# A change to a kernel

A Trainium2 kernel in raw Bass. Each change is traced through the code before it is run; then its result is given, and at the end why.

## The inputs

From the reference program:

~~~python
D_MODEL = 1024
BATCH = 1
SEQ = 512
DEPTH = 1
D_CONV = D_MODEL
CONV_K = 3
HEAD_DIM = 64
N_HEADS = D_MODEL // HEAD_DIM
N_KV_HEADS = 4
GROUP = N_HEADS // N_KV_HEADS
D_ATTN = N_HEADS * HEAD_DIM
D_KV = N_KV_HEADS * HEAD_DIM
WINDOW = 128
BLOCK = 128
ROPE_THETA = 10000.0
D_FF = 2816
N_MOD = 9
EPS = 1e-6
ADA_INIT = 0.5
NEG_INF = -1e30
IN_SPLITS = [D_CONV, D_CONV, D_CONV, D_ATTN, D_KV, D_KV, D_MODEL, D_MODEL]
IN_OFFSETS = [int(o) for o in np.cumsum(IN_SPLITS)[:-1]]
D_IN = int(sum(IN_SPLITS))
MIX_WIDTH = D_MODEL
NSA_WIDTH = MIX_WIDTH // 2
NSA_HEAD_DIM = 64
NSA_HEADS = NSA_WIDTH // NSA_HEAD_DIM
NSA_KV_HEADS = 2
NSA_GROUP = NSA_HEADS // NSA_KV_HEADS
NSA_KV_WIDTH = NSA_KV_HEADS * NSA_HEAD_DIM
CMP_STRIDE = 16
CMP_BLOCK = 2 * CMP_STRIDE
CMP_HIDDEN = 4 * NSA_HEAD_DIM
SEL_BLOCK = 64
N_SELECT = 16
WINDOW_2 = 512
Q_BLOCK = 128
FORCED_SCORE = 1.0e4
MLSTM_WIDTH = MIX_WIDTH - NSA_WIDTH
MLSTM_HEADS = 4
MLSTM_V_DIM = MLSTM_WIDTH // MLSTM_HEADS
def setup_inputs(seed=0):
    out = dict(first_inputs(seed))
    for name, value in second_inputs(seed + 1).items():
        if name != "x":
            out[name + "_2"] = value
    return out
def setup_inputs(seed=0):
    import zlib
    import numpy as np
    out = dict(_drawn_inputs(seed))
    spreads = {}
    factors = {'g_ffn1': 4.738,
     'sinks': 8.0,
     'g_ffn2': 4.909,
     'cmp_pos_k_2': 52.788,
     'cmp_pos_v_2': 7.582,
     'conv_b_2': 6.631,
     'mlstm_norm_2': 3.897,
     'mix_norm_post_2': 3.607,
     'xattn_norm_pre_2': 4.443,
     'mem_norm_2': 2.742,
     'xattn_norm_post_2': 13.285,
     'ffn_norm_pre_2': 11.202,
     'ffn_norm_post_2': 22.535}
    for name, (base, spread) in spreads.items():
        noise = np.random.default_rng([zlib.crc32(name.encode()), seed]).standard_normal(out[name].shape)
        drawn = base * np.exp(spread * noise) if base else spread * noise
        out[name] = __import__('jax').numpy.asarray(drawn.astype(out[name].dtype))
    for name, factor in factors.items():
        out[name] = (out[name] * factor).astype(out[name].dtype)
    return out
~~~

## The kernel

This version passes the check below. Parts that the changes do not touch are left out, as marked.

~~~python
from contextlib import ExitStack
import numpy as np
import concourse.bass as bass
from concourse import mybir
F32 = mybir.dt.float32
F32R = mybir.dt.float32r
ALU = mybir.AluOpType
ACT = mybir.ActivationFunctionType
AX = mybir.AxisListType.X
P = 128
S = 512
D = 1024
# ... lines 13 to 17 left out
HD = 64
# ... lines 19 to 21 left out
BLOCK = P * DT * 2 * P
# ... lines 23 to 27 left out
AT, NB = {}, 0
for _name, _n in SECTIONS:
    AT[_name] = NB
# ... lines 31 to 44 left out
        ("conv", 24), ("mixpre", 8), ("mixpost", 8), ("xpre", 8), ("memn", 8), ("xpost", 8),
        ("fpre", 8), ("fpost", 8), ("conv2", 16), ("conv2b", 4), ("mlnorm", 4), ("pos_k", 16),
        ("pos_v", 16), ("sinks", 16), ("gate_bias", 2))
CAT, NCOL = {}, 0
# ... lines 49 to 55 stand in the diff
    KAT[_name] = NCONST
    NCONST += _n
NDIST = S + P
class Joined:
# ... lines 60 to 66 left out
        self.sem, self.names, self.given = sem, names, 0
# ... lines 68 to 74 left out
def build(nc, ten):
    ctx = ExitStack()
    with ctx:
        def sem(name):
            return ctx.enter_context(nc.semaphore(name))
        def alloc(stack, name, shape, dt=F32):
            return stack.enter_context(nc.sbuf_tensor(name, shape, dt))
        def sb(name, shape, dt=F32):
            return alloc(ctx, name, shape, dt)
        cols = sb("cols", [P, NCOL])
        mods = sb("mods", [P, 72])
        gains = sb("gains", [P, 5, DT])
        negsink = sb("negsink", [P, 16])
        halfnorm = sb("halfnorm", [P, 4])
        c_act = sb("c_act", [P, DT])
        eps, warm = sb("eps", [P, 1]), sb("warm", [P, 1])
        root, rinv = sb("root", [P, 2 * NT]), sb("rinv", [P, 2 * NT])
        twosum = sb("twosum", [P, 2 * NT])
        bsum, xgain2 = sb("bsum", [P, NT]), sb("xgain2", [P, 2, 2])
        gfinal2, fgain = sb("gfinal2", [P, 2, 2]), sb("fgain", [P, DT])
        with ExitStack() as s:
            t_hi3 = alloc(s, "t_hi3", [P, 3, 4, 256], F32R)
        x = sb("x", [P, DT, S])
# ... lines 98 to 106 left out
        act_hi, act_lo = sb("act_hi", [P, DT, S], F32R), sb("act_lo", [P, DT, S], F32R)
        raw = [sb(f"raw{k}", [P, DT, 256]) for k in range(2)]
        w_hi = [sb(f"w_hi{k}", [P, DT, 256], F32R) for k in range(2)]
        with ExitStack() as s:
            ada_slots += [alloc(s, f"ada_slot{b}", [P, 2, D]) for b in (4, 5)]
        w_lo = [sb(f"w_lo{k}", [P, DT, 256], F32R) for k in range(2)]
        normed_pair = sb("normed", [P, 2, S])
        normed = [normed_pair[:, k, :] for k in range(2)]
        with ExitStack() as s:
            k1_lo = alloc(s, "k1_lo", [P, 2, S], F32R)
        act32 = sb("act32", [P, 2, S])
# ... lines 118 to 121 left out
        square_pair = sb("square", [P, 2, S])
        square = [square_pair[:, k, :] for k in range(2)]
        sumsq = sb("sumsq", [P, S])
        with ExitStack() as s:
            alloc(s, "consts_hole", [P, KAT["tri"]])
            s_lo31 = alloc(s, "s_lo31", [P, 3, 4, P], F32R)
        with ExitStack() as s:
            alloc(s, "consts_hole2", [P, KAT["cos"]])
            sc0_tiles = alloc(s, "sc0", [P, NT, 2, HD])
            sc0 = [sc0_tiles[:, n] for n in range(NT)]
            vpad, pt0 = alloc(s, "vpad", [P, P]), alloc(s, "pt0", [P, P])
        consts = sb("consts", [P, NCONST])
        zeros = sb("zeros", [P, 256])
        ones = sb("ones", [P, P])
        w2 = sb("w2", [P, 2, 2, HD])
        quarter_sum = sb("quarter_sum", [P, 32])
        ada_part = [sb(f"ada_part{k}", [P, 32]) for k in range(2)]
        ps = ctx.enter_context(nc.psum_tensor("ps", [P, 8, S], F32))
# ... lines 140 to 146 stand in the diff
            relb = alloc(s, "relb", [97, 8, P])
            biasrow = [alloc(s, f"biasrow{h}", [P, NDIST]) for h in range(8)]
        with ExitStack() as s:
            hid_hi, hid_lo = alloc(s, "hid_hi", [P, 8, S], F32R), alloc(s, "hid_lo", [P, 8, S], F32R)
# ... lines 151 to 167 left out
            with ExitStack() as t:
                q1 = alloc(t, "q1", [P, 8, S])
                k1_hi = alloc(t, "k1_hi", [P, 2, S], F32R)
                v1 = alloc(t, "v1", [P, NT, 256])
                with ExitStack() as r:
                    sig = [alloc(r, f"sig{k}", [P, S]) for k in range(2)]
# ... lines 174 to 179 stand in the diff
        with ExitStack() as s:
            alloc(s, "hid_hi_hole3", [P, 8, S]), alloc(s, "hid_lo_hole3", [P, 8, S])
            with ExitStack() as t:
                act_full = alloc(t, "act_full", [P, DT, S])
# ... lines 184 to 203 left out
        gu = [normed_pair, act32]
        with ExitStack() as s:
# ... lines 206 to 216 left out
            with ExitStack() as t:
# ... lines 218 to 220 left out
                usum = square_pair
# ... lines 222 to 225 left out
            with ExitStack() as t:
# ... lines 227 to 232 left out
                sc2 = [normed_pair, act32, square_pair]
# ... lines 234 to 258 left out
        def const(name, n=None):
            width = dict(CONSTS)[name] if n is None else n
            return consts[:, KAT[name]:KAT[name] + width]
        ident = const("ident")
# ... lines 263 to 268 left out
        x_in, cols_in, consts_in, w2_in = sem("x_in"), sem("cols_in"), sem("consts_in"), sem("w2_in")
# ... lines 270 to 293 left out
        silu_ready, hid_ready = sem("silu_ready"), sem("hid_ready")
        early_used, early_hi, early_lo = sem("early_used"), sem("early_hi"), sem("early_lo")
        first_hi, second_quarter = sem("first_hi"), sem("second_quarter")
        relb_ready, brow_sum, brow_copied = sem("relb_ready"), sem("brow_sum"), sem("brow_copied")
        brow_out = sem("brow_out")
# ... lines 299 to 305 stand in the diff
        pt_ready, pv_done = sem("pt_ready"), sem("pv_done")
        out_hi, out_lo = sem("out_hi"), sem("out_lo")
        y_out = sem("y_out")
        tail_done, tail_used = sem("tail_done"), sem("tail_used")
        tail_square, tail_summed, tail_gained = sem("tail_square"), sem("tail_summed"), sem("tail_gained")
# ... lines 311 to 315 left out
        cp = Steps(sem("cmp_pe"), ["gateT", "swap", "hiddenT", "kcmp", "vcmp"])
# ... lines 317 to 412 left out
        def quad(k, row, column):
            bank = (2 * k, 2 * k + 1, 4 + 2 * k, 5 + 2 * k)[row]
            return ps[:, bank, HALF * column:HALF * column + HALF]
        def quad_row(k, row):
            bank = (2 * k, 2 * k + 1, 4 + 2 * k, 5 + 2 * k)[row]
# ... lines 418 to 444 left out
        def _(sp):
            def load(p, k, stored=None):
                at = 2 * p + k if stored is None else stored
                src = ten["weights"][bass.ds(at * BLOCK, BLOCK)]
                sp.dma_start(raw[k][:].rearrange("p t n -> p (t n)"),
                             src.rearrange("(p n) -> p n", p=P)).then_inc(raw_in[k], 16)
# ... lines 451 to 453 left out
            def load_ada(b, k):
                src = ten["ada"][bass.ds(b * BLOCK, BLOCK)]
                sp.dma_start(ada_raw[k][:].rearrange("p t n -> p (t n)"),
                             src.rearrange("(p n) -> p n", p=P)).then_inc(ada_in[k], 16)
# ... lines 458 to 470 left out
            sp.dma_start(ident, ten["consts"][:, 0:P]).then_inc(ident_in, 16)
# ... lines 472 to 483 left out
            sp.dma_start(consts[:, P:], ten["consts"][:, P:]).then_inc(consts_in, 16)
# ... lines 485 to 514 left out
        def _(pe):
            norms, halves = [0], [0]
            def mm(out, lhsT, rhs, start=True, stop=True):
                return nc.tensor.matmul(out, lhsT, rhs, start=start, stop=stop)
# ... lines 519 to 524 left out
            def first_block_fm(p, k, rounded, ready, offset=0):
# ... lines 526 to 528 left out
                for t in range(DT):
                    cuts = [slice(u * P, u * P + P) for u in range(2)]
                    pe.wait_ge(act32_ready, rounded + t + 1)
                    for u in range(2):
                        out = ps[:, 2 * k + u, :]
                        mm(out, w_hi[k][:, t, cuts[u]], act_hi[:, t, :], t == 0, False)
                        mm(out, w_lo[k][:, t, cuts[u]], act_hi[:, t, :], False, False)
                    pe.wait_ge(act_ready, ready + t + 1)
                    for u in range(2):
                        last = mm(ps[:, 2 * k + u, :], w_hi[k][:, t, cuts[u]], act_lo[:, t, :], False,
                                  t == DT - 1)
                last.then_inc(block_done, 1)
            def block_fm(p, k, sources, ready=None, tiles=DT, n=S, offset=0, between=None,
# ... lines 542 to 548 left out
                for t in range(tiles):
                    if first_half is not None and t == 4:
                        pe.wait_ge(split_lo, b + 1)
                    if between is not None and t == 2:
                        between()
# ... lines 554 to 563 left out
            def block_by_halves(b, offset):
                k = b % 2
                for t in range(DT):
# ... lines 567 to 571 left out
                    for u in range(2):
                        cut = slice(u * P, u * P + P)
                        out = ps[:, 2 * k + u, :]
                        mm(out, w_hi[k][:, t, cut], act_hi[:, t, :], t == 0, False)
                        mm(out, w_hi[k][:, t, cut], act_lo[:, t, :], False, False)
                        last = mm(out, w_lo[k][:, t, cut], act_hi[:, t, :], False, t == DT - 1)
                last.then_inc(block_done, 1)
            def seven_products(p, k, idx, offset):
# ... lines 580 to 584 left out
                w, s2, ahi, alo = (w_hi[k], w_lo[k]), (s_hi[k], s_lo[k]), act_hi, act_lo
# ... lines 586 to 630 left out
            def block_tm(p, k, hi, lo, tokens=NT, offset=0, between=None):
                b = 2 * p + k
                pe.wait_ge(split_lo, b + 1)
                pe.wait_ge(block_used, b + 1 - offset)
                for i in range(tokens):
                    if between is not None and i == tokens // 2:
                        between()
                    out = ps[:, 2 * k + i // 2, (i % 2) * 256:(i % 2) * 256 + 256]
                    cut = slice(i * P, i * P + P)
                    for t in range(DT):
                        mm(out, hi[:, t, cut], w_hi[k][:, t, :], t == 0, False)
                        mm(out, lo[:, t, cut], w_hi[k][:, t, :], False, False)
                        last = mm(out, hi[:, t, cut], w_lo[k][:, t, :], False, t == DT - 1)
                last.then_inc(block_done, 1)
# ... lines 645 to 786 left out
            def token_tail(b, tiles):
# ... lines 788 to 795 left out
                def sums(h, src, stop=False):
                    for i in range(2):
                        at = 2 * h + i
                        last = mm(ps[:, 4, at:at + 1], src[:, i * P:i * P + P], ones[:, 0:1], False, stop and i == 1)
                    return last
                def begin_sums(h):
                    mm(ps[:, 4, 2 * h:2 * h + 2], zeros[:, 0:P], ones[:, 0:2], True, False)
                    pe.wait_ge(tail_summed, h + 1)
                    sums(h, sumsq[:, token_half(h)])
                def half_rstd(h):
                    pe.wait_ge(rinv_ready, norms[0] + 1)
                    for i in range(2):
                        at = 2 * h + i
                        last = mm(tail_rstd(h)[:, i * P:i * P + P],
                                  rinv[:, at:at + 1].to_broadcast([P, P]), ident)
# ... lines 811 to 836 left out
            def ffn(idx, b0, act_base, offset=0, begin=None, paired=False, tail=False):
                src = [(act_hi, act_lo)] * 2
# ... lines 839 to 841 left out
                for third, n in enumerate(THIRDS):
                    s = (b0 + 12 * third) // 2
                    for first, end in gu_loops(n, ada):
                        if paired and third == 0:
                            two_blocks(b0, act_base, offset)
                            block_by_halves(b0 + 2, offset)
                            block_fm(s + 1, 1, src, offset=offset)
# ... lines 849 to 852 left out
                        if not paired and third == 0 and first == 0:
                            first_block_fm(s, 0, 8 * (2 * idx), act_base, offset)
                            block_fm(s, 1, src, offset=offset, first_half=2 if idx == 1 else None)
                            first = 1
                        if plain > first:
                            with pe.Fori(first, plain) as i:
                                for k in range(2):
                                    block_fm(s + i, k, src, offset=offset)
# ... lines 861 to 883 left out
            def attention(g0, g1, fill=None, behind=None, ahead=None):
                def part(r):
# ... lines 886 to 894 left out
                    if AT["mv"] <= b < AT["mv"] + 2:
# ... lines 896 to 898 left out
                        for t in range(4 * (c % 2), 4 * (c % 2) + 4):
                            mm(out, act_hi[:, t, cut], w_hi[k][:, t, :], t == 0, False)
                            mm(out, act_lo[:, t, cut], w_hi[k][:, t, :], False, False)
                            last = mm(out, act_hi[:, t, cut], w_lo[k][:, t, :], False, t == DT - 1)
                    else:
                        cut = slice(u * P, u * P + P)
                        out = ps[:, 7, :]
                        for t in (2 * c, 2 * c + 1):
                            mm(out, w_hi[k][:, t, cut], act_hi[:, t, :], t == 0, False)
                            mm(out, w_hi[k][:, t, cut], act_lo[:, t, :], False, False)
                            last = mm(out, w_lo[k][:, t, cut], act_hi[:, t, :], False, t == DT - 1)
# ... lines 910 to 943 left out
                def turn(g):
# ... lines 945 to 955 left out
                    if ph == "sparse" and br == 0:
                        nc.tensor.transpose(turned_both(g), sc(g).rearrange("p a n -> p (a n)"),
                                            ident).then_inc(turned, 1)
                        return
                    for a in range(2):
                        for k, w in key_tiles(g):
                            last = nc.tensor.transpose(turned_to(g, w, k + P)[:, a, k:],
                                                       sc(g)[:, a, k:k + w], ident)
# ... lines 964 to 1084 left out
            for i in range(NT):
                last = mm(ps[:, 5, i * P:i * P + P], rinv[:, i:i + 1].to_broadcast([P, P]), ident)
# ... lines 1087 to 1092 left out
            act = [(act_hi, act_lo)] * 2
# ... lines 1094 to 1096 left out
            with pe.Fori(1, 6) as i:
                for k in range(2):
                    block_fm(AT["conv"] // 2 + i, k, act)
            mix = [(act_hi, act_lo), (hid_hi, hid_lo)]
# ... lines 1101 to 1120 stand in the diff
            with pe.Fori(0, 2) as i:
                for k in range(2):
                    block_fm(AT["attnproj"] // 2 + i, k, [(hid_hi, hid_lo)] * 2)
            for q in range(3):
                block_fm(AT["out1"] // 2 + q // 2, q % 2, act, (act_ready, 16))
            last_block(AT["out1"] + 3, act_hi, act_lo)
# ... lines 1127 to 1132 left out
            for t in range(DT):
                mm(ps[:, 2, :], w_hi[1][:, t, 0:P], act_hi[:, t, :], t == 0, False)
                mm(ps[:, 2, :], w_hi[1][:, t, 0:P], act_lo[:, t, :], False, False)
                last = mm(ps[:, 2, :], w_lo[1][:, t, 0:P], act_hi[:, t, :], False, t == DT - 1)
            last.then_inc(block_done, 1)
            def shift_forget():
                pe.wait_ge(block_used, used(AT["misc"]))
                mm(ps[0:P - FROW, 6, :], ident[:, FROW:P], irow[:]).then_inc(mp.sem, mp.one("shift"))
            block_tm(AT["vv"] // 2, 0, act_hi, act_lo, between=shift_forget)
            wait(ca, "gsig")
            wait(md, "nabs")
            for i in range(NT):
                last = nc.tensor.transpose(ps[:, 6, i * P:i * P + P], gsig[:, i * P:i * P + P], ident)
            last.then_inc(cp.sem, cp.one("gateT"))
            pe.wait_ge(block_used, used(AT["kvc"]))
            for u in range(2):
                last = mm(ps[:, 4 + u, :], const("swap"), kvc[:, u, :])
            last.then_inc(cp.sem, cp.one("swap"))
            block_fm(AT["kk"] // 2, 1, act)
            wait(md, "a")
            for i in range(NT):
                last = nc.tensor.transpose(ps[:, 7, i * P:i * P + P], irow[:, i * P:i * P + P], ident)
# ... lines 1155 to 1173 left out
            def query_piece(first, end):
# ... lines 1175 to 1178 left out
                for t in range(first, end):
                    for u in range(2):
                        cut = slice(u * P, u * P + P)
                        out = ps[:, 2 + u, :]
                        mm(out, w_hi[1][:, t, cut], act_hi[:, t, :], t == 0, False)
                        mm(out, w_hi[1][:, t, cut], act_lo[:, t, :], False, False)
                        last = mm(out, w_lo[1][:, t, cut], act_hi[:, t, :], False, t == DT - 1)
# ... lines 1186 to 1190 left out
            for e in range(2):
                for i in range(2):
                    last = nc.tensor.transpose(ps[:, 6, (2 * e + i) * 64:(2 * e + i) * 64 + 62],
                                               hc[0:62, e, i * P:i * P + P], ident[0:62, 0:62])
# ... lines 1195 to 1216 left out
            def maximum(h, bank):
                row = slice(32 * h, 32 * h + 1)
                mm(ps[:, bank, :], ones[row, :], frow[row, :]).then_inc(mp.sem, mp.one(f"max{h}"))
# ... lines 1220 to 1269 left out
            mixed_hi, mixed_lo = Joined(nq_hi, act_hi), Joined(nq_lo, act_lo)
# ... lines 1271 to 1289 left out
            for i in range(NT):
                last = nc.tensor.transpose(ps[:, 4, i * P:i * P + P], dinv[:, i * P:i * P + P], ident)
# ... lines 1292 to 1294 left out
            for h in heads4:
                for i in range(NT):
                    last = mm(ps[:, 4 + h, i * P:i * P + P],
                              rinvT[:, i, h:h + 1].to_broadcast([P, P]), ident)
# ... lines 1299 to 1310 left out
            for q in range(8):
                b = AT["memk"] + q
                if q < 4:
                    block_fm(b // 2, b % 2, memory, (mem_ready, 0), n=MEM, offset=4,
                             between=spread if q == 1 else None)
                else:
                    block_tm(b // 2, b % 2, mn_hi, mn_lo, tokens=2, offset=4,
                             between=sums_alone if q == 4 else None)
# ... lines 1319 to 1326 left out
            def cross_out(u, first, end):
# ... lines 1328 to 1332 left out
                for t in range(first, end):
                    pe.wait_ge(out_lo, outs_before[L2] + t + 1)
                    mm(ps[:, u, :], w_hi[0][:, t, cut], act_hi[:, t, :], t == 0, False)
                    mm(ps[:, u, :], w_hi[0][:, t, cut], act_lo[:, t, :], False, False)
                    last = mm(ps[:, u, :], w_lo[0][:, t, cut], act_hi[:, t, :], False, t == DT - 1)
# ... lines 1338 to 1344 left out
            last_block(AT["xo"] + 3, act_hi, act_lo, begin=begin_three_stats)
# ... lines 1346 to 1348 left out
        def _(act):
# ... lines 1350 to 1367 left out
            def squares(t, src, n=S):
                nn = norms[0]
                if t == 0:
                    if nn:
                        act.wait_ge(ms_ready, nn)
                    fn(sumsq[:, 0:n], src, ACT.Square).then_inc(sq_ready, 1)
# ... lines 1374 to 1380 left out
                fn(square[t % 2][:, 0:n], src, ACT.Square).then_inc(sq_ready, 1)
# ... lines 1382 to 1385 left out
            def prenorm(shift=None, first=0, end=DT, after=None, full=None):
                for t in range(first, end):
# ... lines 1388 to 1391 left out
                    if shift is None:
                        source = gained[t % 4] if full is None else full[:, t, :]
                        fn(act_hi[:, t, :], source).then_inc(act32_ready, 1)
                    else:
                        fn(act_hi[:, t, :], gained[t % 4], ACT.Identity,
                           bias=shift[:, t:t + 1]).then_inc(act32_ready, 1)
            def prenorm_full(shift):
# ... lines 1399 to 1401 left out
                for t in range(DT):
                    act.wait_ge(normed_ready, count["normed"] + 1)
                    count["normed"] += 1
                    fn(act_hi[:, t, :], gained[t % 4], ACT.Identity,
# ... lines 1406 to 1409 left out
            def ffn_seven(idx, b0, source):
# ... lines 1411 to 1449 left out
                for third, n in enumerate(THIRDS):
                    b = b0 + 12 * third
                    for j in range(n):
# ... lines 1453 to 1456 left out
                        if (third, j) == (0, 3):
                            act.wait_ge(block_done, done(b))
                            fn(act_hi[:, 0:4, token_half(1)], t1_raw[:]).then_inc(t_high, 1)
# ... lines 1460 to 1575 left out
            def attention(g0, g1, fill=None, ahead=None):
# ... lines 1577 to 1598 left out
                def outs(g):
                    target = {"local": hid_hi, "sparse": nq_hi, "cross": act_hi}[items[g][0]]
# ... lines 1601 to 1729 left out
            def rotated_high(r):
                act.wait_ge(rope_done, r + 1)
# ... lines 1732 to 1734 left out
            for r in range(5):
                b = AT["q"] + r
                hi_next(b)
                act.wait_ge(block_done, done(b))
# ... lines 1739 to 1747 stand in the diff
            rotated_high(4)
            attention(0, L1, AT["za"])
            count["half"] += 4
            hi_next(AT["attnproj"])
            act.wait_ge(block_used, used(AT["attnproj"] - 1))
            fn(q1[:], q1[:], ACT.Sigmoid).then_inc(sig_ready, 1)
            def merged_high(q):
                act.wait_ge(merged_ready, q + 1)
                for t in (2 * q, 2 * q + 1):
                    fn(act_hi[:, t, :], y[:, t, :]).then_inc(merged_hi, 1)
# ... lines 1758 to 1781 left out
            wait(cp, "swap")
# ... lines 1783 to 1793 left out
            fn(nq_hi[:, 0:2, :], ps[:, 0:2, :], scale=-HD ** -0.5).then_inc(qk_hi, 1)
# ... lines 1795 to 1826 left out
            fn(nq_hi[:, 2:4, :], ps[:, 2:4, :], scale=-HD ** -0.5).then_inc(qk_hi, 1)
# ... lines 1828 to 1876 left out
            for h in heads4:
                wait(md, f"m{h}")
                fn(act_hi[:, 4 + h, :], num[:, h, :]).then_inc(ma.sem, ma.one(f"hi{h}"))
# ... lines 1880 to 1935 left out
        def _(pool):
# ... lines 1937 to 1941 left out
            for t in range(4):
# ... lines 1943 to 1946 left out
                ins = nc.gpsimd.tensor_tensor(w_lo[1][:, pair, :], raw[1][:, pair, :],
# ... lines 1948 to 1978 left out
            for t in range(4):
                pair = slice(2 * t, 2 * t + 2)
                ins = nc.gpsimd.tensor_tensor(w_lo[1][:, pair, :], raw[1][:, pair, :],
# ... lines 1982 to 1984 left out
        def _(dve):
# ... lines 1986 to 1990 left out
            def link(ins):
                ins.then_inc(v_step, 1)
                count["step"] += 1
                dve.wait_ge(v_step, count["step"])
# ... lines 1995 to 2039 left out
            def prenorm_pair(gain, first):
# ... lines 2041 to 2044 left out
                for t in range(first, first + 2):
                    count["act32"] += 1
                    dve.wait_ge(act32_ready, count["act32"])
                    v.tensor_tensor(act_lo[:, t, :], gained[t % 4], act_hi[:, t, :].bitcast(F32),
                                    ALU.subtract).then_inc(act_ready, 1)
            def prenorm(gain, shift=None, begin=None):
                def low(t):
                    dve.wait_ge(act32_ready, count["act32"] - DT + t + 1)
                    high = act_hi[:, t, :].bitcast(F32)
                    if shift is None:
                        ins = v.tensor_tensor(act_lo[:, t, :], gained[t % 4], high, ALU.subtract)
                    else:
                        ins = v.scalar_tensor_tensor(out=act_lo[:, t, :], in0=gained[t % 4],
# ... lines 2058 to 2080 left out
            def update_last(b, gate, third):
                k = b % 2
                for u in range(2):
# ... lines 2084 to 2090 left out
                    if gate is not None:
                        ins = v.scalar_tensor_tensor(out=x[:, m, :], in0=sums, scalar=gate[:, m:m + 1],
# ... lines 2093 to 2095 left out
                    else:
                        ins = v.tensor_tensor(y[:, m, :], y[:, m, :], sums, ALU.add)
# ... lines 2098 to 2154 left out
            def ada_first_block(b):
                dve.wait_ge(ada_first_in[b], 16)
                acc = ada_acc[b // 4]
                for u in range(2):
# ... lines 2159 to 2162 left out
                    else:
                        dve.wait_ge(ada_step, 2 * b + u)
                        ins = v.scalar_tensor_tensor(out=acc[:], in0=ada_slots[b][:, u, :],
# ... lines 2166 to 2168 left out
            def first_low(u):
                dve.wait_ge(split_hi if u else first_hi, 1)
                half = slice(4 * u, 4 * u + 4)
                ins = v.tensor_tensor(w_lo[0][:, half, :], raw[0][:, half, :],
# ... lines 2173 to 2184 left out
            def token_tail(b0, tiles):
# ... lines 2186 to 2190 left out
                def sum_half(h):
                    at = sumsq[:, token_half(h)]
                    dve.wait_ge(tail_square, 3 if h else 1)
                    for u in range(2):
                        ins = v.tensor_tensor(at, at, tail_squares(2 * h)[:, u * HALF:u * HALF + HALF], ALU.add)
# ... lines 2196 to 2315 left out
            def ffn_seven(idx, b0, gate):
# ... lines 2317 to 2327 left out
                def low(b):
                    p, k = divmod(b, 2)
                    dve.wait_ge(split_hi, b + 1)
                    ins = v.tensor_tensor(w_lo[k][:], raw[k][:], w_hi[k][:].bitcast(F32), ALU.subtract)
# ... lines 2332 to 2361 left out
                def add_products(b):
# ... lines 2363 to 2367 left out
                    link(v.tensor_tensor(early, up_late.unsqueeze(1).to_broadcast([P, 2, HALF]),
                                         quad_row(k, 2), ALU.add))
                    link(v.tensor_tensor(late, up_early.unsqueeze(1).to_broadcast([P, 2, HALF]),
                                         quad_row(k, 0), ALU.add))
                    link(v.tensor_tensor(up_early, up_late, quad(k, 1, 1), ALU.add))
# ... lines 2373 to 2408 left out
                for third, n in enumerate(THIRDS):
                    b = b0 + 12 * third
                    for j in range(n):
# ... lines 2412 to 2417 left out
                        if (third, j) == (0, 3):
                            dve.wait_ge(t_high, sums + 4)
                            late = token_half(1)
                            v.tensor_tensor(act_lo[:, 0:4, late], t1_raw[:],
                                            act_hi[:, 0:4, late].bitcast(F32), ALU.subtract).then_inc(t_low, 1)
# ... lines 2423 to 2444 left out
            def attention(g0, g1, fill=None, take_half=None, ahead=None):
                def bias(g):
# ... lines 2447 to 2452 left out
                    for a in range(2):
                        least = 3e38
                        if ph == "local":
                            add = const("mask")[:, 256 - nk:256]
                            least = negsink[:, 2 * j + a:2 * j + a + 1]
                        elif ph == "sparse":
                            first = P * (NT - 1 - n)
                            row = table[:, j + 4 * a, :]
                            add = row[:, first + 31:S:16] if br == 0 else row[:, first:S]
                        else:
                            add = zeros[:, 0:nk]
# ... lines 2464 to 2467 left out
                def norm(g):
# ... lines 2469 to 2471 left out
                    link(v.reciprocal(w[:], den[g % 3][:]))
                    if ph == "sparse" and n == 0 and br == 0:
                        link(v.tensor_scalar(w[:], w[:], const("valid"), None, ALU.mult))
# ... lines 2475 to 2483 left out
                def outs(g):
                    hi_to, lo_to = {"local": (hid_hi, hid_lo), "sparse": (nq_hi, nq_lo),
                                    "cross": (act_hi, act_lo)}[items[g][0]]
# ... lines 2487 to 2562 left out
            v.memset(zeros[:], 0.0)
# ... lines 2564 to 2567 left out
            link(v.memset(rel[96:97, :], 1.0))
# ... lines 2569 to 2591 left out
            link(v.tensor_tensor(ada_part[0][:], ident[:, 0:32], ident[:, 32:64], ALU.add))
            link(v.tensor_tensor(ada_part[1][:], ident[:, 64:96], ident[:, 96:P], ALU.add))
# ... lines 2594 to 2608 left out
            link(last)
            for i in range(4):
                for u in range(2):
# ... lines 2612 to 2621 left out
                    link(v.tensor_scalar(conv[u][:], cu[u][:, 0:S], col("conv", j), None, ALU.mult))
                    for tap in (1, 2):
                        link(v.scalar_tensor_tensor(out=conv[u][:], in0=cu[u][:, tap:tap + S],
# ... lines 2625 to 2633 left out
                for u in range(2):
                    link(v.tensor_scalar(hid_hi[:, 2 * i + u, :], bconv[u][:], 1.0, None, ALU.mult))
# ... lines 2636 to 2638 left out
            with dve.Fori(0, 4) as i:
                for k in range(2):
                    lo(AT["zconv"] // 2 + i + k, 1 - k)
                    dve.wait_ge(sig_ready, 2 * i + k + 1)
                    tile = y[:, bass.ds(2 * i + k, 1), :].rearrange("p a n -> p (a n)")
                    v.tensor_tensor(tile, sig[k][:], ps[:, 2 * k + 1, :],
# ... lines 2645 to 2654 stand in the diff
                if r < 4:
                    pair = slice(2 * r, 2 * r + 2)
                    v.tensor_tensor(hid_lo[:, pair, :], q1[:, pair, :], hid_hi[:, pair, :].bitcast(F32),
                                    ALU.subtract).then_inc(qk_lo, 1)
# ... lines 2659 to 2661 left out
            for r in range(5):
                b = AT["q"] + r
                lo_next(b)
                if r:
                    rope(r - 1, b - 1)
                if r > 1:
                    rotated_low(r - 2)
                dve.wait_ge(unrot_ready, r + 1)
                dve.wait_ge(consts_in, 16)
                if r:
                    dve.wait_ge(rope_done, r)
                cos = const("cos").unsqueeze(1).to_broadcast([P, 2, S])
                v.tensor_tensor(rcos[:], unrot[b % 2][:], cos, ALU.mult).then_inc(block_used, 1)
                dve.wait_ge(block_used, used(b))
# ... lines 2676 to 2683 stand in the diff
                          banks(b).rearrange("p a n -> p (a n)")).then_inc(block_used, 1)
            attention(0, L1, AT["za"], take_half=lambda i: v.tensor_copy(q1[:, i, :], ps[:, 7, :]))
            def merged_low(q):
                for t in (2 * q, 2 * q + 1):
                    dve.wait_ge(merged_hi, t + 1)
                    v.tensor_tensor(act_lo[:, t, :], y[:, t, :], act_hi[:, t, :].bitcast(F32),
# ... lines 2690 to 2710 left out
            link(v.tensor_tensor(gfinal2[:, :, 1], col("g_final", DT - 2, 2), col("g_final", DT - 2, 2),
# ... lines 2712 to 2715 left out
            link(v.tensor_scalar(twosum[:, 0:NT], ps[:, 4, 0:NT], EPS * D, None, ALU.add))
# ... lines 2717 to 2746 left out
            link(v.memset(upad[:, :, 0:3], 0.0))
            link(v.memset(frow[96:P, :], 0.0))
            wait(mp, "shift")
            link(v.tensor_scalar(frow[0:P - FROW, :], ps[0:P - FROW, 6, :],
# ... lines 2751 to 2775 left out
            def blocks_of(e):
# ... lines 2777 to 2780 left out
                for parity in range(2):
                    half = slice(64 * parity, 64 * parity + 64)
                    for a in range(2):
                        src = (kvc if a == parity else kvs)[half, e, :] \
                            .rearrange("p (c j s) -> p j c s", j=8, s=2)
                        for up in range(2):
                            pos = col("pos_k" if e == 0 else "pos_v", 8 * up, 8)[half, :]
                            last = v.tensor_tensor(
                                cb[half, 8 * up:8 * up + 8, 31 * a:31 * a + 31],
                                src[:, :, up:up + 31, parity],
# ... lines 2791 to 2796 left out
            def convolve(e, name):
                dve.wait_ge(block_used, used(AT[name]))
                for u in range(2):
                    j = 2 * e + u
                    link(v.tensor_scalar(usum[:, u, :], upad[:, u, 0:S], col("conv2", j), None,
                                         ALU.mult))
                    for tap in (1, 2, 3):
                        ins = v.scalar_tensor_tensor(out=usum[:, u, :], in0=upad[:, u, tap:tap + S],
# ... lines 2805 to 2808 left out
                        else:
                            link(ins)
# ... lines 2811 to 2820 left out
            take_low(AT["nqa"], nq_lo[:, 0:2, :], 2, (-HD ** -0.5, nq_hi[:, 0:2, :]))
# ... lines 2822 to 2838 left out
            link(v.memset(vpad[:], 0.0))
# ... lines 2840 to 2847 left out
            v.tensor_scalar(mqk[:, 2:4, :], mqk[:, 2:4, :], HD ** -0.5, None,
                            ALU.mult).then_inc(cd.sem, cd.one("mk"))
            take_low(AT["nqb"], nq_lo[:, 2:4, :], 3, (-HD ** -0.5, nq_hi[:, 2:4, :]))
# ... lines 2851 to 2856 left out
            def masked(h):
                wait(ma, f"nmax{h}")
                split = nmax[h][:].rearrange("p (i n) -> p i n", n=P)
                v.tensor_tensor(diag[h].rearrange("p (i n) -> p i n", n=P), split,
                                const("maskT").unsqueeze(1).to_broadcast([P, NT, P]),
# ... lines 2862 to 2913 left out
            def mlstm_low(h):
                wait(ma, f"hi{h}")
                v.tensor_tensor(act_lo[:, 4 + h, :], num[:, h, :], act_hi[:, 4 + h, :].bitcast(F32),
# ... lines 2917 to 2950 left out
            def keep_sums():
# ... lines 2952 to 2954 left out
                link(v.tensor_tensor(xgain2[:, :, 1], col("xpost", DT - 2, 2), col("xpost", DT - 2, 2),
                                     ALU.mult))
            def memory_block(q, between=None):
                b = AT["memk"] + q
                lo_next(b)
                if between is not None:
                    between()
# ... lines 2962 to 3006 left out
            for q in range(3):
# ... lines 3008 to 3011 left out
                for t in (2 * q, 2 * q + 1):
                    if t == 0:
                        link(cross_product(t, xsum))
                    else:
                        link(cross_product(t, xprod[t % 2]))
                        total = v.tensor_tensor(xsum[:], xsum[:], xprod[t % 2][:], ALU.add)
                        if t < 5:
                            link(total)
# ... lines 3020 to 3038 left out
            link(v.tensor_tensor(low, rinv[:, 0:NT], ps[:, 4, NT:2 * NT], ALU.mult))
            link(v.scalar_tensor_tensor(out=high, in0=ps[:, 4, 2 * NT:3 * NT], scalar=2.0, in1=low,
                                        op0=ALU.mult, op1=ALU.add))
            link(v.tensor_tensor(low, high, rinv[:, 0:NT], ALU.mult))
            link(v.tensor_tensor(low, low, bsum[:], ALU.add))
# ... lines 3044 to 3050 left out
            def final_low(t):
                count["act32"] += 1
                dve.wait_ge(act32_ready, count["act32"])
                v.tensor_tensor(act_lo[:, t, :], act_full3[:, t, :], act_hi[:, t, :].bitcast(F32),
# ... lines 3055 to 3079 left out
def heads_to_rows(head_of, n):
    return np.concatenate([np.arange(HD) + HD * head_of(i) for i in range(n)])
def tiles(w):
    rows, n = w.shape
    out = np.zeros((P, DT, n), w.dtype)
    out[:, :rows // P] = w.reshape(rows // P, P, n).transpose(1, 0, 2)
    return out
def weight_blocks(a):
    blocks = []
    def add(*parts):
        blocks.append(np.concatenate([tiles(w) for w in parts], axis=2))
# ... lines 3091 to 3100 left out
    def cut(w, sizes):
        return np.split(w, np.cumsum(sizes)[:-1], axis=1)
# ... lines 3103 to 3120 left out
    misc = np.zeros((D, 2 * P), nq.dtype)
# ... lines 3122 to 3136 left out
    pairs(np.concatenate([w_out[rows], w_out[512:]]))
# ... lines 3138 to 3142 left out
    return np.stack(blocks).reshape(-1)
def ada_blocks(w):
    return np.ascontiguousarray(w.reshape(DT // 2, 2, P, 9, D).transpose(3, 0, 2, 1, 4)).reshape(-1)
def columns(a):
    out = np.zeros((P, NCOL), np.float32)
    def put(name, vec):
        part = np.asarray(vec).reshape(-1, P).T
        out[:, CAT[name]:CAT[name] + part.shape[1]] = part
    for name, key in (("c", "c"), ("b_ada", "b_ada"), ("g_ffn1", "g_ffn1"), ("g_mix", "g_mix"),
# ... lines 3152 to 3157 left out
        put(name, a[key])
# ... lines 3159 to 3163 left out
    return out
def constants():
    out = np.zeros((P, NCONST), np.float32)
    def put(name, value):
# ... lines 3168 to 3185 stand in the diff
    put("valid", (p[:, None] >= 31).astype(np.float32))
    return out
def bias_selector():
    buckets, far = 32, 128
    dist = S - 1 - np.arange(NDIST)
    n = np.maximum(dist, 0)
    half = buckets // 2
    nf = np.maximum(n, 1).astype(np.float32)
    large = half + (np.log(nf / half) / np.float32(np.log(far / half)) * half).astype(np.int32)
    bucket = np.where(n < half, n, np.minimum(large, buckets - 1))
    out = np.zeros((33, NDIST), np.float32)
    out[bucket, np.arange(NDIST)] = (dist >= 0)
    out[32] = np.where(dist >= 0, 0.0, NEG)
    return out
def kernel(**inputs):
    from concourse import bacc
    from concourse.bass_utils import run_bass_kernel_spmd
    a = {name: np.asarray(value) for name, value in inputs.items()}
    arrays = {
        "x": np.ascontiguousarray(a["x"][0].T.reshape(DT, P, S).transpose(1, 0, 2)),
        "mem": np.ascontiguousarray(a["mem_2"][0].T.reshape(DT, P, MEM).transpose(1, 0, 2)),
# ... lines 3207 to 3211 left out
        "rel": np.ascontiguousarray(a["rel_bias_2"].T),
        "w2k": np.ascontiguousarray(a["cmp_w2_k_2"][0]),
        "w2v": np.ascontiguousarray(a["cmp_w2_v_2"][0]),
    }
    nc = bacc.Bacc("TRN2", target_bir_lowering=False, num_devices=1)
    ten = {name: nc.dram_tensor(f"in_{name}", value.shape, F32, kind="ExternalInput").ap()
           for name, value in arrays.items()}
    ten["out"] = nc.dram_tensor("result", (P, DT, S), F32, kind="ExternalOutput").ap()
# ... lines 3220 to 3222 left out
    return np.ascontiguousarray(result.transpose(1, 0, 2).reshape(D, S).T)[None]
~~~

## The check

Each version is built for the chip and then run in the instruction-level simulator with its race detector on. The run must end, and the outputs must be finite and agree with the reference within bounds. A version can fail by a data race, a semaphore race, a deadlock, NaN or inf, wrong values, a read of memory that it has not written, or a refusal by the build. The simulator fills memory that was never written with NaN and refuses most reads of bytes that still belong to an earlier tile. The race detector takes semaphore waits and drains, with what follows from them, as order. Queue order serves between TensorE's matmuls and transposes, except in the row-tile case below; on another engine it does not order a compute instruction's write after an earlier compute instruction's read, whatever the distance. It also counts as data races, when nothing orders them, two engines on one PSUM bank and 32-partition quadrant, reads included; two matmuls from different row tiles of one tiling mode into one bank and quadrant; and two Pool instructions in which different Q7 cores both read or both write the same 16 partitions, the cores being counted from each operand's start partition. A wait on an engine's compute instruction covers its earlier compute instructions. Most reads of SBUF or PSUM bytes last written under another tensor's name are refused, padding included.

## Change 1, to the kernel above

~~~diff
--- before.py
+++ after.py
@@ -49,7 +49,7 @@
 for _name, _n in COLS:
     CAT[_name] = NCOL
     NCOL += _n
-CONSTS = (("ident", 128), ("rot", 128), ("swap", 128), ("tri", 512), ("cos", 512), ("sin", 512),
+CONSTS = (("ident", 128), ("swap", 128), ("tri", 512), ("cos", 512), ("sin", 512),
           ("mask", 256), ("maskT", 128), ("valid", 1))
 KAT, NCONST = {}, 0
 for _name, _n in CONSTS:
@@ -140,7 +140,7 @@
         nmx = [sb(f"nmx{k}", [P, 2]) for k in range(3)]
         den = [sb(f"den{k}", [P, 2]) for k in range(3)]
         inv = [sb(f"inv{k}", [P, 2]) for k in range(3)]
-        sb("tile_fill", [P, 208])
+        sb("tile_fill", [P, 336])
         with ExitStack() as s:
             selector = alloc(s, "selector", [97, NDIST])
             rel = alloc(s, "rel", [97, 8])
@@ -174,6 +174,7 @@
                 with ExitStack() as r:
                     unrot = [alloc(r, f"unrot{k}", [P, 2, S]) for k in range(2)]
                 rcos = act32
+                rotated = [normed_pair, square_pair]
                 with ExitStack() as r:
                     pt1 = [alloc(r, f"pt1_{k}", [P, 2, 256]) for k in range(2)]
                     sc1 = [alloc(r, f"sc1_{k}", [P, 2, 272]) for k in range(3)]
@@ -299,7 +300,7 @@
         table_in = sem("table_in")
         cgate_ready, sig_ready, merged_ready = sem("cgate_ready"), sem("sig_ready"), sem("merged_ready")
         merged_hi = sem("merged_hi")
-        unrot_ready, rot_sum, rope_done = sem("unrot_ready"), sem("rot_sum"), sem("rope_done")
+        unrot_ready, rot_ready, rope_done = sem("unrot_ready"), sem("rot_ready"), sem("rope_done")
         qk_hi, qk_lo = sem("qk_hi"), sem("qk_lo")
         scores_ready, biased, sink_set = sem("scores_ready"), sem("biased"), sem("sink_set")
         exp_done, probs_ready, turned = sem("exp_done"), sem("probs_ready"), sem("turned")
@@ -1101,20 +1102,10 @@
             with pe.Fori(0, 4) as i:
                 for k in range(2):
                     block_fm(AT["zconv"] // 2 + i, k, mix, (hid_ready, FT))
-            def rotate(r, k):
-                pe.wait_ge(unrot_ready, r + 1)
-                pe.wait_ge(consts_in, 16)
-                if r:
-                    pe.wait_ge(rope_done, r)
-                for u in range(2):
-                    last = mm(ps[:, 4 + u, :], const("rot"), unrot[k][:, u, :])
-                last.then_inc(rot_sum, 1)
             for r in range(5):
                 b = AT["q"] + r
                 block_fm(b // 2, b % 2, act)
-                if r:
-                    rotate(r - 1, (b - 1) % 2)
-            block_tm(AT["v"] // 2, 1, act_hi, act_lo, between=lambda: rotate(4, 0))
+            block_tm(AT["v"] // 2, 1, act_hi, act_lo)
             pe.wait_ge(qk_lo, 5)
             attention(0, L1, AT["za"])
             pe.wait_ge(out_lo, outs_before[L1])
@@ -1739,9 +1730,13 @@
                 if r == 0:
                     act.wait_ge(block_used, used(b - 1))
                 if r >= 2:
-                    act.wait_ge(rot_sum, r - 1)
+                    act.wait_ge(rot_ready, 64 * (r - 1))
                 fn(unrot[b % 2][:], ps[:, 2 * (b % 2):2 * (b % 2) + 2, :],
                    scale=-HD ** -0.5 if r < 4 else 1.0).then_inc(unrot_ready, 1)
+                act.wait_ge(unrot_ready, r + 1)
+                for i in range(4):
+                    out, row = slice(32 * i, 32 * i + 32), 32 * (i ^ 1)
+                    act.dma_start(rotated[r % 2][out, :, :], unrot[b % 2][row:row + 32, :, :]).then_inc(rot_ready, 16)
                 if r:
                     rotated_high(r - 1)
             hi_next(AT["v"])
@@ -2645,10 +2640,10 @@
                                     ALU.mult).then_inc(block_used, 1)
             def rope(r, b):
                 out = q1[:, 2 * r:2 * r + 2, :] if r < 4 else q1[:, 0:2, :]
-                dve.wait_ge(rot_sum, r + 1)
+                dve.wait_ge(rot_ready, 64 * r + 64)
                 dve.wait_ge(consts_in, 16)
                 sin = const("sin").unsqueeze(1).to_broadcast([P, 2, S])
-                link(v.tensor_tensor(out, ps[:, 4:6, :], sin, ALU.mult))
+                link(v.tensor_tensor(out, rotated[r % 2][:], sin, ALU.mult))
                 v.tensor_tensor(out, out, rcos[:], ALU.add).then_inc(rope_done, 1)
             def rotated_low(r):
                 dve.wait_ge(qk_hi, r + 1)
@@ -2676,8 +2671,8 @@
             b = AT["v"]
             lo_next(b)
             link(v.tensor_scalar(const("mask"), const("mask"), -1.0, None, ALU.mult))
+            rope(4, b - 1)
             rotated_low(3)
-            rope(4, b - 1)
             rotated_low(4)
             dve.wait_ge(block_done, done(b))
             v.tensor_copy(v1[:].rearrange("p i n -> p (i n)"),
@@ -3168,18 +3163,12 @@
         out[:, KAT[name]:KAT[name] + value.shape[1]] = value
     p = np.arange(P)
     put("ident", np.eye(P))
-    rot = np.zeros((P, P))
-    for m in range(P):
-        d = m % HD
-        src = m + HD // 2 if d < HD // 2 else m - HD // 2
-        rot[src, m] = -1.0 if d < HD // 2 else 1.0
-    put("rot", rot)
     put("swap", np.eye(P)[(p + 64) % P])
     put("tri", (np.arange(S)[None, :] >= p[:, None]).astype(np.float32))
     freq = (1.0 / np.float32(10000.0) ** (np.arange(0, HD, 2, dtype=np.float32) / np.float32(HD)))
     ang = freq.astype(np.float32)[p % (HD // 2)][:, None] * np.arange(S, dtype=np.float32)[None, :]
     put("cos", np.cos(ang))
-    put("sin", np.sin(ang))
+    put("sin", np.where(p[:, None] % HD < HD // 2, -np.sin(ang), np.sin(ang)))
     diff = P + p[:, None] - np.arange(2 * P)[None, :]
     put("mask", np.where((diff >= 0) & (diff < P), 0.0, NEG))
     put("maskT", np.where(p[None, :] >= p[:, None], 0.0, NEG))
~~~

### Trace

**1. Hunks in order.**
- CONSTS drops "rot" (128 columns). Every KAT offset from "swap" on falls by 128.
- `tile_fill` grows from 208 to 336 columns.
- `rotated = [normed_pair, square_pair]`, each [128, 2, 512] fp32.
- Semaphore `rot_sum` becomes `rot_ready`.
- PE: `rotate` and its matmuls into banks 4 and 5 go, with their waits on `unrot_ready`, `consts_in` and `rope_done`.
- ACT: each round r waits for its own `unrot_ready`, then issues four DMAs from `unrot[b % 2]` to `rotated[r % 2]`, each adding 16 to `rot_ready`. The reuse wait becomes `64 * (r - 1)`.
- DVE: `rope` waits for `64 * r + 64` and reads `rotated[r % 2]`. `rope(4)` moves ahead of `rotated_low(3)`.
- Host: "rot" is removed and "sin" carries a sign.

**2. Space and layout.** `consts` loses 128 × 4 = 512 bytes per partition and `tile_fill` gains 512, so later tensors keep their addresses. The overlays follow: `consts_hole` is `KAT["tri"]` wide, now 128 + 128 = 256, and `s_lo31` needs 3·4·128 = 1536 columns, exactly tri, cos and sin. `consts_hole2` ends at `KAT["cos"]`, where `sc0` takes 512. The relative overlap is unchanged.

**3. Arithmetic.** Output rows 0..31 take source rows 32..63 (i = 0, i ^ 1 = 1), rows 32..63 take 0..31, and rows 64..127 repeat this. The old matrix gave -1 times row m+32 for d < 32, and +1 times row m-32 otherwise. The new "sin" is negative exactly for p % 64 < 32. The product agrees, and the fp32 copy is exact.

**4. Operand legality.** Each DMA steps partitions only in dim 0: 32 partitions, then [2, 512] along the free dimension. Both sides are fp32 SBUF, issued from ACT, with no cast. The DVE product has [128, 2, 512] operands starting at partition 0. Both are legal.

**5. Removed PE waits.** Does PE still have order before `const("swap")`? It waits for `block_used` at `used(AT["kvc"])`, long after DVE passed `dve.wait_ge(consts_in, 16)` and incremented `block_used`. Banks 4 and 5 lose a user, and attention still follows `pe.wait_ge(qk_lo, 5)`. This closes.

**6. Does each DMA see its source?** Round r writes `unrot`, increments `unrot_ready` to r+1, and ACT waits for r+1 before issuing. All 128 rows are written. This closes on that wait.

**7. Overwrites of `rotated`.** Round 2 writes `normed_pair`, last read by `rope(0)`. ACT ran `rotated_high(0)` at the end of round 1, with `act.wait_ge(rope_done, 1)`. Rounds 3 and 4 follow `rope_done` 2 and 3 in the same way. The earlier users of normed and square are largely in omitted lines; round 0 follows `block_used` of the last zconv block, so the printed lines show no conflict.

**8. Moved `rope(4)`.** It writes `q1[:, 0:2, :]`. `rotated_high(0)` read it, covered by the `qk_hi` 1 wait of `rotated_low(0)`. DVE's own read in `rotated_low(0)` precedes later `link` waits, for example in `rope(2)`, which cover it. `rope(4)` waits for 320, and ACT issues round 4's DMAs before `rotated_high(3)`, so no cycle appears.

**9. What can meet `rot_ready >= 64`?** Run ACT by hand:
- r = 0: issues D0 (four DMAs, +64 in total). There is no `rot_ready` wait and no `rotated_high`.
- r = 1: waits for `block_done` of q+1. The test `if r >= 2` is false. It writes the other `unrot`, waits for `unrot_ready` 2, then issues D1 (four DMAs, +64). Only then does `rotated_high(0)` wait for `rope_done` 1.

Nothing printed in ACT waits for D0 before D1.

**10. Could another engine hold D1 back until D0 lands?** D1 needs block q+1 from PE. Block q+1 can depend on DVE's low split of its weights and on `block_used`. DVE's round 0 runs `lo_next(q)`, then the `rcos` product, which waits for `unrot_ready` 1 and increments `block_used`. It does not wait for `rot_ready`. The first such wait is in `rope(0)`, in DVE's round 1 after `lo_next(q+1)`. The bodies of `hi_next` and `lo_next` are omitted, but no printed `rot_ready` wait lies before `rope(0)`. PE no longer touches the rotation at all. Thus D0 and D1 can be in flight together.

**11. Consequence.** DVE's `dve.wait_ge(rot_ready, 64)` for `rope(0)` can be reached by, say, 48 from D0 and 16 from D1. The Trainium skill's page "DMA: Bandwidth & Descriptors" says that two DMAs in flight on one semaphore let the later one's early engine completions fill the count, and that completion is not FIFO per issuing engine. One ACT queue is therefore no cure. `rope(0)` could then read unfinished rows of `normed_pair`.

**12. Later rounds.** At r = 2, ACT waits for 64 with D1 possibly outstanding, after `rope_done` 1, which itself rests on the ambiguous wait. D2 is issued after `rope_done` 1, which proves only that the count reached 64, not 128. `rope(1)` waits for 128 while D1 and D2 may both run, and rounds 3 and 4 repeat this. The last wait, 320, needs every increment and is exact.

**13. Weighing.** Values, layout, space and progress close. In time, a block of matmuls is much longer than a small DMA, so values in the simulator would probably be right. The ordering fault does not depend on that timing: the wait for 64 has eight candidate DMAs and nothing separates D0 from D1. A data race on `rotated[0]` is the same fault's shadow; the semaphore wait itself is met first. The forecast is a semaphore race on `rot_ready` at `rope(0)`.

Verdict before the run: it fails with a semaphore race (chance of passing: 14 in 100).

### Result

The version failed with a semaphore race.

~~~text
SemaphoreRace: Activation (I-9725) increments semaphore 176:rot_ready from 64 to 80 and is not ordered after DVE (I-12976)'s wait for it >= 64, which can be met by Activation (I-9715) (incremented it to 16), Activation (I-9716) (incremented it to 32), Activation (I-9717) (incremented it to 48), Activation (I-9718) (incremented it to 64) and also by Activation (I-9716) (incremented it to 32), Activation (I-9717) (incremented it to 48), Activation (I-9718) (incremented it to 64) and this update: on hardware the wait may pass after either.
~~~

## Trying a fix

Step 11 found this fault: I-9715 to I-9718 match D0's four DMAs and I-9725 one of D1's. I-12976 is `rope(0)`'s wait for 64. A repair can let ACT see D0 complete before issuing D1, likewise every later round, needing no further semaphore.

~~~diff
--- before.py
+++ after.py
@@ -1735,4 +1735,6 @@
                    scale=-HD ** -0.5 if r < 4 else 1.0).then_inc(unrot_ready, 1)
                 act.wait_ge(unrot_ready, r + 1)
+                if r:
+                    act.wait_ge(rot_ready, 64 * r)
                 for i in range(4):
                     out, row = slice(32 * i, 32 * i + 32), 32 * (i ^ 1)
~~~

Each round's DMAs now follow the full count of the rounds before, so D1's increments come after the four that `rope(0)` counts, and the waits for 128, 192, 256 and 320 are exact. Earlier DMAs need nothing from ACT once issued, so no cycle arises. Space and semaphore count stay. The remaining risk is a hidden data race on `normed_pair` or `square_pair`, whose other users stand partly in left-out lines. Chance of passing: 85 in 100.

The patched version passed the check.

The pass confirms that waiting for `64 * r` before each round's DMAs removes the ambiguity, and shows no data race behind it; the patched version was not run on a chip. It cures the fault. It gives up the overlap of one round's DMAs with the next round's, though the alternating buffers and the DMA rotation stay. The wait under `if r >= 2:` is now redundant, since the previous round already waited for that count.

## Why change 1 failed

The deciding rule is the Trainium skill's, under "DMA: Bandwidth & Descriptors": two DMAs in flight on one semaphore can fill each other's count. Before the change, PE raised `rot_sum` once per round and waited for `rope_done` before the next `rotate`, so no later increment could stand in. Four DMAs of one round may share a semaphore, because each wait asks for their full total.

A chip is exposed to the same stale read; how often its timing would show it was not run.

The trace in hindsight. The forecast was right, and steps 9 to 11 decided it. Step 12's account of later rounds holds on recount: 128, 192 and 256 were ambiguous too, and only 320 takes all twenty DMAs. In the patched version each of these waits counts completed rounds alone.

Step 10 rested on the omitted `hi_next` and `lo_next`, and the failing result settles that they do not add the missing order. Step 7 left the earlier users of `normed_pair` and `square_pair` partly open; the pass of the patched version, which keeps those buffers, answers this for the checker.

To carry over. When matmuls are replaced by DMAs that alternate between two buffers, check for each wait below the final total whether the next round's DMAs on that semaphore are ordered after that wait, or after all the increments that it counts; either order is enough, and with neither the wait is ambiguous. A reuse wait that starts only at round 2 leaves rounds 0 and 1 in flight together, so give each in-flight buffer its own count, or issue the next round's DMAs after the reader's wait has passed or, as in this patch, after the issuing engine's own wait for the full count so far.
